# A change to a kernel

A Trainium2 kernel in raw Bass. Each change is traced through the code before it is run; then its result is given, and at the end why.

## The inputs

From the reference program:

~~~python
D_MODEL = 2048
BATCH = 1
SEQ = 256
DEPTH = 1
N_HEADS_MLA = 8
Q_LORA = 512
KV_LORA = 256
MLA_NOPE = 128
MLA_ROPE = 64
MLA_V = 128
MLA_QK = MLA_NOPE + MLA_ROPE
DIL_GROUPS = ((128, 1), (512, 4), (2048, 16))
N_DIL_GROUPS = len(DIL_GROUPS)
N_HEADS_DIL = 8
DIL_HEAD = 128
DIL_ROT = DIL_HEAD // 4
ROPE_THETA = 500000.0
D_FF = 5632
PLE_DIM = 256
EPS = 1e-6
Q_BLOCK = 128
NEG = -1e30
OFF_CQ = 0
OFF_CKV = OFF_CQ + Q_LORA
OFF_KR = OFF_CKV + KV_LORA
OFF_DIL = OFF_KR + MLA_ROPE
DIL_QKV = N_DIL_GROUPS * 3 * N_HEADS_DIL * DIL_HEAD
OFF_GATE = OFF_DIL + DIL_QKV
N_BRANCH = 2
D_IN = OFF_GATE + N_BRANCH * D_MODEL
kernel_name = "hybrid_mla_dilated_gated_macaron"
_drawn_inputs = setup_inputs
def setup_inputs(seed: int = 0) -> dict:
    key = jax.random.key(seed)
    ks = jax.random.split(key, 32)
    f32 = jnp.float32
    def nrm(k, shape, fan):
        return jax.random.normal(k, shape, f32) * fan ** -0.5
    def gain(k, shape):
        return 1.0 + 0.1 * jax.random.normal(k, shape, f32)
    Dp = DEPTH
    return {
        "x": jax.random.normal(ks[0], (BATCH, SEQ, D_MODEL), f32),
        "p": jax.random.normal(ks[1], (DEPTH, BATCH, SEQ, PLE_DIM), f32),
        "positions": jnp.arange(SEQ, dtype=jnp.int32)[None, :]
        + jax.random.randint(ks[2], (BATCH, 1), 0, 4096, dtype=jnp.int32),
        "g_ffn1": gain(ks[3], (Dp, D_MODEL)),
        "w1_gate": nrm(ks[4], (Dp, D_MODEL, D_FF), D_MODEL),
        "w1_up": nrm(ks[5], (Dp, D_MODEL, D_FF), D_MODEL),
        "w1_down": nrm(ks[6], (Dp, D_FF, D_MODEL), D_FF),
        "g_mix": gain(ks[7], (Dp, D_MODEL)),
        "w_in": nrm(ks[8], (Dp, D_MODEL, D_IN), D_MODEL),
        "g_cq": gain(ks[9], (Dp, Q_LORA)),
        "w_uq": nrm(ks[10], (Dp, Q_LORA, N_HEADS_MLA * MLA_QK), Q_LORA),
        "g_ckv": gain(ks[11], (Dp, KV_LORA)),
        "w_ukv": nrm(ks[12], (Dp, KV_LORA, N_HEADS_MLA * (MLA_NOPE + MLA_V)), KV_LORA),
        "g_q_mla": gain(ks[13], (Dp, MLA_QK)),
        "g_k_mla": gain(ks[14], (Dp, MLA_QK)),
        "g_q_dil": gain(ks[15], (Dp, N_DIL_GROUPS, DIL_HEAD)),
        "g_k_dil": gain(ks[16], (Dp, N_DIL_GROUPS, DIL_HEAD)),
        "w_br_mla": nrm(ks[17], (Dp, N_HEADS_MLA * MLA_V, D_MODEL), N_HEADS_MLA * MLA_V),
        "w_br_dil": nrm(ks[18], (Dp, N_HEADS_DIL * DIL_HEAD, D_MODEL), N_HEADS_DIL * DIL_HEAD),
        "w_o": nrm(ks[19], (Dp, D_MODEL, D_MODEL), D_MODEL),
        "g_ffn2": gain(ks[20], (Dp, D_MODEL)),
        "w2_gate": nrm(ks[21], (Dp, D_MODEL, D_FF), D_MODEL),
        "w2_up": nrm(ks[22], (Dp, D_MODEL, D_FF), D_MODEL),
        "w2_down": nrm(ks[23], (Dp, D_FF, D_MODEL), D_FF),
        "g_ple": gain(ks[24], (Dp, D_MODEL)),
        "w_ple_gate": nrm(ks[25], (Dp, D_MODEL, D_MODEL), D_MODEL),
        "w_ple_proj": nrm(ks[26], (Dp, PLE_DIM, D_MODEL), PLE_DIM),
    }
def setup_inputs(seed=0):
    import zlib
    import numpy as np
    out = dict(_drawn_inputs(seed))
    spreads = {}
    factors = {'g_cq': 6.361,
     'g_ckv': 4.235,
     'g_q_mla': 6.081,
     'g_k_mla': 6.695,
     'g_q_dil': 6.84,
     'g_k_dil': 7.211,
     'g_ple': 37.093,
     'g_ffn2': 3.411}
    for name, (base, spread) in spreads.items():
        noise = np.random.default_rng([zlib.crc32(name.encode()), seed]).standard_normal(out[name].shape)
        drawn = base * np.exp(spread * noise) if base else spread * noise
        out[name] = __import__('jax').numpy.asarray(drawn.astype(out[name].dtype))
    for name, factor in factors.items():
        out[name] = (out[name] * factor).astype(out[name].dtype)
    return out
~~~

## The kernel

This version passes the check below. Parts that the changes do not touch are left out, as marked.

~~~python
from contextlib import ExitStack
import concourse.bass as bass
from concourse import mybir
ALU = mybir.AluOpType
ACT = mybir.ActivationFunctionType
AX_X = mybir.AxisListType.X
F32 = mybir.dt.float32
F32R = mybir.dt.float32r
BF16 = mybir.dt.bfloat16
I32 = mybir.dt.int32
ds = bass.ds
P = 128
BANK = 512
SLOTS = 4
UNIT = 1024
EPS = 1e-6
PRIMED = 1
# ... lines 18 to 25 left out
        self.eng, self.sem, self.n, self.past = eng, sem, 0, 0
# ... lines 27 to 35 left out
def hybrid_layer(nc, out, x, p, positions, g_ffn1, w1_gate, w1_up, w1_down, g_mix, w_in, g_cq, w_uq,
# ... lines 37 to 39 left out
    _, S, D = x.shape
# ... lines 41 to 43 left out
    QK = g_q_mla.shape[1]
    GROUPS, HD = g_q_dil.shape[1:]
    NOPE = HD
    ROPE = QK - NOPE
    H = w_br_dil.shape[1] // HD
    ROT = HD // 4
    LAT = LQ + LKV + ROPE
    OFF_GATE = LAT + GROUPS * 3 * H * HD
    NF = inverse_frequencies.shape[1]
    T, KD, KF = S // P, D // P, FF // P
# ... lines 54 to 56 left out
    NG = LQ // P + LKV // P
    FFN_TURNS, FFN_BODY = FF // BANK, 2 * KD // 2
    MERGE_TURNS, MERGE_BODY = D // BANK, 2 * (KD // 2 + H // 2)
# ... lines 60 to 63 left out
    (U_GU1, U_DOWN1, U_LAT, U_V0, U_UQ, U_UKV, U_V1, U_QK, U_V2, U_MERGE, U_WO, U_GU2, U_DOWN2, U_PLE) = starts
    UNITS = sum(counts)
    DOWN_ORDER = (0, 1, 2, 11, 3, 4, 16, 5, 17, 6, 18, 7, 19, 8, 20, 9, 21, 10, 12, 13, 14, 15)
    DOWN_PAIRS = (11, 16, 17, 18, 19, 20, 21)
# ... lines 68 to 71 left out
    with ExitStack() as ctx:
        def sem(name):
            return ctx.enter_context(nc.semaphore(name))
        def sb(name, shape, dt=F32):
            return ctx.enter_context(nc.sbuf_tensor(name, shape, dt))
        ps = ctx.enter_context(nc.psum_tensor("ps", [P, 8, BANK], F32))
# ... lines 78 to 89 left out
        KB = 1024
# ... lines 91 to 93 left out
        def whole(name, where, shape, dt=F32):
            return nc.alloc_sbuf_tensor_at(name, shape, dt, offset=front + where)
        res = whole("res", 0, [P, T, D])
        hT = whole("hT", 16 * KB, [P, KD, 2, S], F32R)
        hTh, hTl = hT[:, :, 0, :], hT[:, :, 1, :]
# ... lines 99 to 101 left out
        def at(name, where, shape, dt=F32):
            size = 4
            for n in shape[1:]:
                size *= n
            assert where + size <= room, (name, where, size, room)
            return nc.alloc_sbuf_tensor_at(name, shape, dt, offset=base + where)
# ... lines 108 to 110 left out
        FH, FL = at("FH", 0, [P, 4, 3, P], F32R), at("FL", 6 * KB, [P, 4, 3, P], F32R)
        sums, ends = at("sums", 12 * KB, [P, 4, BANK]), at("ends", 20 * KB, [P, 4, BANK])
        TH, TL = at("TH", 28 * KB, [P, 4, BANK], F32R), at("TL", 36 * KB, [P, 4, BANK], F32R)
        whole_x, forms = at("whole_x", 28 * KB, [P, 3, 2, S]), at("forms", 36 * KB, [P, 4, 3, P])
# ... lines 115 to 117 left out
        for q in range(len(DOWN_PAIRS)):
            place, where = (at, 97 * KB) if q == 0 else (whole, 32 * KB + (q - 1) * 3 * KB) if q < 6 else (at, 92 * KB)
# ... lines 120 to 122 left out
        sg, gs = at("sg", 88 * KB, [P, T, BANK]), at("gs", 92 * KB, [P, T, BANK])
        junk = at("junk", 88 * KB, [P, UNIT])
        grow_1, grow_rest = at("grow_1", 16 * KB, [KD, P]), at("grow_rest", 17 * KB, [3 * KD + NG + 2, P])
        angle, turns, freq = (at(n, 96 * KB + 256 * j, [P, NF]) for j, n in enumerate(("angle", "turns", "freq")))
        pos_i, pos_f = at("pos_i", 96 * KB + 768, [P, T], I32), at("pos_f", 96 * KB + 800, [P, T])
        q_tok, kv_tok = at("q_tok", 0, [P, T, H * QK]), at("kv_tok", 16 * KB, [P, T, H * (NOPE + HD)])
        cTh, cTl = at("cTh", 32 * KB, [P, NG, S], F32R), at("cTl", 38 * KB, [P, NG, S], F32R)
        nT = at("nT", 32 * KB, [P, H, 2, S])
        rh = at("rh", 48 * KB, [P, T, 2, H, ROPE])
        rT = at("rT", 56 * KB, [P, 2, H // 2, S])
        sq = at("sq", 56 * KB, [P, H * QK])
        tmpA, tmpB = at("tmpA", 62 * KB, [P, H, ROPE // 2]), at("tmpB", 63 * KB, [P, H, ROPE // 2])
        k_rot = at("k_rot", 96 * KB, [P, T, ROPE])
        c_tok = at("c_tok", 88 * KB, [P, T, LAT])
        prob_m, pT_m = at("prob_m", 88 * KB, [P, 2, 2 * P]), at("pT_m", 90 * KB, [P, 2 * P])
        om = at("om", 0, [P, H, 2, S], F32R)
        omh, oml = om[:, :, 0, :], om[:, :, 1, :]
        qT, kT = at("qT", 16 * KB, [P, H, GROUPS, S]), at("kT", 40 * KB, [P, H, GROUPS, S])
        vd = at("vd", 64 * KB, [P, GROUPS, T * UNIT])
        tok = at("tok", 88 * KB, [P, T, UNIT])
        ropeA, ropeB = (at(n, 96 * KB + 512 * j, [P, H, ROT // 2]) for j, n in enumerate(("ropeA", "ropeB")))
        prob_d, pT_d = at("prob_d", 88 * KB, [P, 2, 6 * P]), at("pT_d", 94 * KB, [P, 6 * P])
        sg_first = at("sg_first", 97 * KB, [P, T, BANK])
        od = at("od", 16 * KB, [P, H, 2, S], F32R)
# ... lines 147 to 152 stand in the diff
        raw_in = [sem(f"raw_in{j}") for j in range(SLOTS)]
        hi_ready, lo_ready = sem("hi_ready"), sem("lo_ready")
        unit_done = sem("unit_done")
        x_first, x_in = sem("x_first"), [sem(f"x_in{j}") for j in range(4)]
        ident_in, row1_in, rows_in, consts_in, gains_in, p_in = (
            sem(n) for n in ("ident_in", "row1_in", "rows_in", "consts_in", "gains_in", "p_in"))
        ones_ready, gains_turned, gcol_ready, angles_ready, tables_ready = (
            sem(n) for n in ("ones_ready", "gains_turned", "gcol_ready", "angles_ready", "tables_ready"))
        ss_ready, var_ready, dev_ready, inv_ready = (sem(n) for n in ("ss_ready", "var_ready", "dev_ready", "inv_ready"))
        turned, tr_hi, tr_lo = sem("turned"), sem("tr_hi"), sem("tr_lo")
        sig_ready, am_ready, a_turned, a_raw, ah_ready, a_ready = (
            sem(n) for n in ("sig_ready", "am_ready", "a_turned", "a_raw", "ah_ready", "a_ready"))
        forms_raw, forms_hi, forms_ready, sums_ready, TH_ready, TL_ready, fast_done, p1_out, g1_free, ends_ready, ups_out, a_forms_raw, a_forms_hi, a_forms_ready, g1_out = (
            sem(n) for n in ("forms_raw", "forms_hi", "forms_ready", "sums_ready", "TH_ready", "TL_ready", "fast_done",
                             "p1_out", "g1_free", "ends_ready", "ups_out", "a_forms_raw", "a_forms_hi", "a_forms_ready", "g1_out"))
        res_ready = sem("res_ready")
        lat_tok, lat_ss, lat_var, lat_dev, lat_ready = (
            sem(n) for n in ("lat_tok", "lat_ss", "lat_var", "lat_dev", "lat_ready"))
        uq_tok, ukv_tok, uq_tok_1, ukv_tok_1 = (sem(n) for n in ("uq_tok", "ukv_tok", "uq_tok_1", "ukv_tok_1"))
        mla_sq, mla_var, mla_dev, mla_inv, mla_scaled, q_rotated, mla_ready, mla_turned, rT_q, rT_k, nT_even, nT_odd = (
            sem(n) for n in ("mla_sq", "mla_var", "mla_dev", "mla_inv", "mla_scaled", "q_rotated", "mla_ready",
                             "mla_turned", "rT_q", "rT_k", "nT_even", "nT_odd"))
        dil_tok, dil_sq, dil_ss, dil_var, dil_dev, dil_ready, dil_turned, dil_T, dil_v = (
            sem(n) for n in ("dil_tok", "dil_sq", "dil_ss", "dil_var", "dil_dev", "dil_ready", "dil_turned",
                             "dil_T", "dil_v"))
        score_done, masked, exp_done, prob_ready, prob_turned, pT_ready, pv_done, o_hi, o_lo = (
            sem(n) for n in ("score_done", "masked", "exp_done", "prob_ready", "prob_turned", "pT_ready",
# ... lines 180 to 185 stand in the diff
        dve_step = sem("dve_step")
        ssq = small[:, 0:4]
        var, dev, inv, nwt = (small[:, 4 + 2 * j:6 + 2 * j] for j in range(4))
        css, cvar, cdev, cinv, cnwt = (small[:, 12 + 4 * j:16 + 4 * j] for j in range(5))
        mss, mvar, mdev, minv, mnwt = (small[:, 32 + 32 * j:64 + 32 * j] for j in range(5))
        dss, dvar, ddev, dinv, dnwt = (small[:, 32 + 32 * j:48 + 32 * j] for j in range(5))
        s_max, s_bias, s_sum, s_inv = (small[:, 192 + 16 * j:208 + 16 * j] for j in range(4))
        kss_m = small[:, 10:12]
        FAST_TURNS, FAST_PAIRS = range(1, FFN_TURNS - 1), (1, 3, 5)
        def fast(n):
# ... lines 196 to 204 stand in the diff
            return K == KF and i < K and DOWN_ORDER[i // 2] in DOWN_PAIRS
        def fasts_down(r, half, i):
            return (r // 2) * FASTS + TURN_FASTS + half * len(DOWN_PAIRS) + DOWN_PAIRS.index(DOWN_ORDER[i // 2])
        def down_forms(r, c):
            return [(r // 2 * len(DOWN_PAIRS) + q, q, p) for q, p in enumerate(DOWN_PAIRS) if p // 2 == c]
        CHUNK_HIGHS = (4, 5, 6, 8, 9, 10, 12, 13)
        def left_blocks(K, k):
            if K == KF:
# ... lines 213 to 217 left out
        LAST = [(0, 0, BANK, 4), (0, BANK, UNIT, 5), (1, 0, BANK, 6), (1, BANK, BANK + S, 7), (1, BANK + S, UNIT, 0)]
# ... lines 219 to 222 left out
        def _(sp):
            def wide(n, j, w, k, c0, width=UNIT, waits=1):
                sp.wait_ge(lo_ready, n + waits - SLOTS)
                sp.dma_start(raw[:, j % SLOTS, 0:width], w[0, k * P:(k + 1) * P, ds(c0, width)])\
                  .then_inc(raw_in[j % SLOTS], 16)
            def square(n, j, w, k, c0, waits=1):
                if waits and not (isinstance(n, int) and n < SLOTS):
                    sp.wait_ge(lo_ready, n + waits - SLOTS)
                sp.dma_start(raw[:, j % SLOTS, :].rearrange("p (k c) -> p k c", k=2),
                             w[0, k * P:(k + 2) * P, ds(c0, BANK)].rearrange("(k p) c -> p k c", p=P))\
                  .then_inc(raw_in[j % SLOTS], 16)
            def load_x(quarter, c0=0, c1=BANK):
                landed = x_first if c1 == S else x_in[quarter]
                c0, c1 = quarter * BANK + c0, quarter * BANK + c1
                sp.dma_start(res[:, :, c0:c1], x[0, :, c0:c1].rearrange("(t p) c -> p t c", p=P))\
                  .then_inc(landed, 16)
            def load_gains():
                r0 = 0
                for g in (g_mix, g_ffn2, g_ple, g_cq, g_ckv, g_q_mla[:, 0:NOPE], g_k_mla[:, 0:NOPE]):
                    n = g.shape[1] // P
                    sp.dma_start(grow_rest[r0:r0 + n, :], g[0].rearrange("(k p) -> k p", p=P)).then_inc(rows_in, 16)
                    r0 += n
            def load_tables():
                sp.dma_start(freq[:, :], inverse_frequencies[0].partition_broadcast(P)).then_inc(consts_in, 16)
                with nc.allow_non_contiguous_dma(reason="256 positions"):
                    sp.dma_start(pos_i[:, :], positions[0].rearrange("(t p) -> p t", p=P)).then_inc(consts_in, 16)
                for dst, src in ((gq_mla, g_q_mla[0]), (gk_mla, g_k_mla[0])):
                    sp.dma_start(dst[:, :], src.partition_broadcast(P)).then_inc(gains_in, 16)
                for dst, src in ((gq_dil, g_q_dil[0]), (gk_dil, g_k_dil[0])):
                    sp.dma_start(dst[:, :, :], src.partition_broadcast(P)).then_inc(gains_in, 16)
# ... lines 253 to 269 left out
            def down(u0, w):
                for half in range(2):
                    for i in range(KF):
                        n, k, c0 = u0 + half * KF + i, place_in(KF, i), half * UNIT
                        waits = 2 if i % 2 == 0 and i >= SLOTS and fast_down(KF, i - SLOTS) else 1
                        if fast_down(KF, i):
                            square(n, i, w, k // 2 * 2, c0 + i % 2 * BANK, waits)
                        else:
                            wide(n, i, w, k, c0, UNIT, waits)
# ... lines 279 to 282 left out
            load_x(0, 0, S)
            gate_up(U_GU1, w1_gate, w1_up, 0)
            down(U_DOWN1, w1_down)
            for k in range(KD):
                wide(U_LAT + k, k, w_in, k, 0, LAT)
# ... lines 288 to 294 left out
            projection(U_V1, V_COLS + 3 * UNIT)
            projection(U_QK, Q_COLS)
            with sp.Fori(0, GROUPS - 1) as g:
                projection(U_QK + KD + g * (2 * KD), K_COLS + g * (3 * UNIT))
                projection(U_QK + 2 * KD + g * (2 * KD), Q_COLS + 3 * UNIT + g * (3 * UNIT))
            projection(U_QK + (2 * GROUPS - 1) * KD, K_COLS + (GROUPS - 1) * 3 * UNIT)
            projection(U_V2, V_COLS + (GROUPS - 1) * 3 * UNIT)
            j = 0
            for w, c0, K in ((w_in, OFF_GATE, KD), (w_in, OFF_GATE + D, KD), (w_br_mla, 0, H), (w_br_dil, 0, H)):
# ... lines 304 to 316 stand in the diff
            gate_up(U_GU2, w2_gate, w2_up, 1)
            down(U_DOWN2, w2_down)
            j = 0
            for h in range(2):
                for k in range(KD):
                    wide(U_PLE + j, j, w_ple_gate, k, h * UNIT)
                    j += 1
                for k in range(PLE // P):
                    wide(U_PLE + j, j, w_ple_proj, k, h * UNIT)
                    j += 1
            for t in range(T):
                sp.wait_ge(res_ready, PRIMED + 12 + t + 1)
                sp.dma_start(out[0, t * P:(t + 1) * P, 0:UNIT], res[:, t, 0:UNIT]).then_inc(out_done, 16)
            for n, (t, c0, c1, b) in enumerate(LAST):
                sp.wait_ge(out_ready, n + 1)
                sp.dma_start(out[0, t * P:(t + 1) * P, UNIT + c0:UNIT + c1], res[:, t, UNIT + c0:UNIT + c1])\
                  .then_inc(out_done, 16)
            sp.wait_ge(out_done, (T + len(LAST)) * 16)
        @block.gpsimd
        def _(pool):
            for s in (a_ready, res_ready, dil_turned, dil_T, dil_ready, m_ready, mprod_ready):
                pool.sem_inc(s, PRIMED)
            pool.memset(ones[:, :], 1.0).then_inc(ones_ready, 1)
        @block.tensor
        def _(pe):
# ... lines 342 to 349 left out
            def wide_unit(n, j, k, hi, lo, b0, width, K):
# ... lines 351 to 353 left out
                mm.then_inc(unit_done, 1)
            def square_unit(n, j, k, hi, lo, b0, K):
                pe.wait_ge(lo_ready, n + 1)
                s = j % SLOTS
                for t in range(T):
                    for kk in range(2):
                        xh, xl = (a[:, k + kk, t * P:(t + 1) * P] for a in (hi, lo))
                        c = slice(kk * BANK, (kk + 1) * BANK)
                        first, last = k + kk == 0, k + kk == K - 1
                        pe.matmul(ps[:, b0 + t, :], xh, wh[:, s, c], start=first, stop=False)
                        pe.matmul(ps[:, b0 + t, :], xh, wl[:, s, c], start=False, stop=False)
                        mm = pe.matmul(ps[:, b0 + t, :], xl, wh[:, s, c], start=False, stop=last)
                mm.then_inc(unit_done, 1)
            def turn_blocks(src, b0, done):
                for c in range(BANK // P):
                    for t in range(T):
                        c0 = (c % 2) * S + t * P
# ... lines 371 to 421 left out
            def fast_turn(u0, f, m):
                u, b0, b1 = u0 + m * FFN_BODY, free_bank(m), free_bank(m + 1)
# ... lines 424 to 427 left out
                for p in range(KD // 2):
# ... lines 429 to 438 left out
                    if p in FAST_PAIRS:
                        q = FAST_PAIRS.index(p)
                        forms = [(FH[:, a, q, :], FL[:, a, q, :]) for a in range(4)]
# ... lines 442 to 446 left out
            def fast_pair(n, j, p, hi, lo, forms, sum_hi, sum_lo, first, last, b0, c12, c21, b1, count):
                s, s1, ka, kb = j % SLOTS, (j + 1) % SLOTS, 2 * p, 2 * p + 1
                def product(bank, x, w, start, stop):
                    (xh, xl), (yh, yl) = x, w
                    pe.matmul(ps[:, bank, :], xh, yh, start=start, stop=False)
                    pe.matmul(ps[:, bank, :], xh, yl, start=False, stop=False)
                    return pe.matmul(ps[:, bank, :], xl, yh, start=False, stop=stop)
                def block(k, t):
                    return hi[:, k, t * P:(t + 1) * P], lo[:, k, t * P:(t + 1) * P]
                def weights(slot, c):
                    return wh[:, slot, c * BANK:(c + 1) * BANK], wl[:, slot, c * BANK:(c + 1) * BANK]
                S1, S3, S2, S4 = forms
                T1, T3, T2, T4 = ((sum_hi[:, a, :], sum_lo[:, a, :]) for a in range(4))
                pe.wait_ge(lo_ready, n + 1)
                product(b0, block(kb, 0), weights(s, 1), False, False)
                product(b1, block(ka, 0), weights(s, 0), first, last).then_inc(unit_done, 1)
                pe.wait_ge(lo_ready, n + 2)
                product(c12, S4, weights(s1, 1), False, False).then_inc(unit_done, 1)
                pe.wait_ge(TL_ready, 2 * count + 1)
                product(b1 + 2, S3, T3, first, last)
                product(b1 + 3, S1, T1, first, last)
                pe.wait_ge(TL_ready, 2 * count + 2)
                product(b1 + 1, S2, T2, first, last)
                product(c21, block(kb, 1), T4, False, False).then_inc(fast_done, 1)
# ... lines 471 to 582 left out
            def turn_heads(heads):
                for h in heads:
                    b, c0 = 4 + h % 4, h * (NOPE + HD)
# ... lines 586 to 597 left out
            for k in range(KD):
                if k == 10:
# ... lines 600 to 602 left out
                    for a in range(2):
                        for h2 in range(H // 2):
                            for t in range(T):
                                c0 = (h2 % 2) * S + t * P
# ... lines 607 to 624 left out
            def mla_values(h, t, m):
                c0 = h * (NOPE + HD) + NOPE
# ... lines 627 to 633 left out
            def qk_pass(s, a, u0, at_last=None):
                for k in range(KD):
                    if k == KD - 1 and at_last:
                        at_last()
                    if k == 11:
                        pe.wait_ge(dil_ready, PRIMED + 2 * s)
                        for h in range(H):
                            for t in range(T):
                                c0 = (4 - 4 * a) * BANK + h * S + t * P
# ... lines 643 to 646 left out
            with pe.Fori(0, GROUPS - 1) as g:
                pe.wait_ge(dil_T, PRIMED + 4 * g)
                qk_pass(2 * g + 1, 1, U_QK + KD + g * (2 * KD))
                pe.wait_ge(dil_T, PRIMED + 4 * g + 2)
                qk_pass(2 * g + 2, 0, U_QK + 2 * KD + g * (2 * KD))
            last = 2 * GROUPS - 1
            pe.wait_ge(dil_T, PRIMED + 2 * last - 2)
# ... lines 654 to 661 left out
            def first_scores():
                pe.wait_ge(dil_T, PRIMED + 4 * GROUPS)
                score(len(items), 0, dil_scores, 4)
            pe.wait_ge(dil_T, PRIMED + 2 * last)
            qk_pass(last + 1, 0, U_V2, first_scores)
            def first_gates(u):
# ... lines 668 to 670 left out
                    pe.wait_ge(gate_out, 1)
                square_unit(U_MERGE + u, u, 2 * (u % (KD // 2)), hTh, hTl, 2, KD)
            attention(len(items), dil_scores, dil_values, GROUPS, prob_d, pT_d, 4, 6, 0, first_gates)
            j = KD
            pe.wait_ge(masked, 2 * len(items))
            pe.wait_ge(pT_ready, 2 * len(items))
            for part, (hi, lo) in enumerate(((omh, oml), (odh, odl))):
                if part:
                    pe.wait_ge(o_lo, 2 * len(items))
# ... lines 680 to 705 stand in the diff
            down(U_DOWN2, aTh, aTl, KF, 3, a_ready, FFN_TURNS, lambda: last_a(1))
            j = 0
            for h in range(2):
                if h:
                    pe.wait_ge(psig_ready, 2)
                for k in range(KD):
                    if h == 0:
                        entry(3, k)
                        if k % 2 == 0:
                            pe.wait_ge(tr_lo, 2 * PAIRS[3] + k + 2)
                        if k == 10:
                            pe.wait_ge(p_in, 16)
                            pe.wait_ge(tr_lo, 2 * PAIRS[3] + KD)
                            for t in range(T):
                                for c in range(PLE // P):
                                    mm = pe.transpose(ps[:, 5, c * S + t * P:c * S + (t + 1) * P],
                                                      p_tok[:, t, c * P:(c + 1) * P], ident[:, :])
                            mm.then_inc(p_turned, 1)
                    wide_unit(U_PLE + j, j, k, hTh, hTl, 0, UNIT, KD)
# ... lines 725 to 745 left out
        def _(act):
# ... lines 747 to 757 left out
            def ahead(n, j):
                split(n + SLOTS, j)
# ... lines 760 to 762 left out
            def high(dst, g0, before, pairs, b0):
                for n, p in enumerate(pairs):
                    act.wait_ge(turned, before + p + 1)
                    for s in range(2):
                        k = 2 * p + s
                        act.activation(dst[:, k, :], ps[:, b0 + n, s * S:(s + 1) * S], ACT.Copy,
                                       scale=gcol[:, g0 + k:g0 + k + 1]).then_inc(tr_hi, 1)
# ... lines 770 to 792 left out
            def gate_up(u0, f):
                for n in range(FFN_TURNS * FFN_BODY):
                    m, v = divmod(n, FFN_BODY)
                    target = n + SLOTS
# ... lines 797 to 830 left out
            def half_split(n, j):
                s = j % SLOTS
                act.wait_ge(raw_in[s], 16 * (n // SLOTS + 1))
                act.wait_ge(unit_done, n - (SLOTS - 1))
                act.activation(wh[:, s, BANK:UNIT], raw[:, s, BANK:UNIT], ACT.Copy).then_inc(hi_ready, 1)
            def sums_high(count, src, dst):
                for a in range(2):
                    act.wait_ge(sums_ready, 2 * count + a + 1)
                    if count and a == 0:
                        act.wait_ge(fast_done, count)
                    act.activation(dst[:, 2 * a:2 * a + 2, :], src[:, 2 * a:2 * a + 2, :], ACT.Copy).then_inc(TH_ready, 1)
# ... lines 842 to 861 left out
            def turned_high(n, i, ready, dst, done):
                act.wait_ge(ready, n + 1)
                act.activation(dst[:, ds(i * 4, 4), :].rearrange("p k s -> p (k s)"), banks(6, UNIT), ACT.Copy)\
                   .then_inc(done, 1)
# ... lines 866 to 950 left out
            for t in range(T):
                for a, (c0, c1) in enumerate(((0, LQ), (LQ, LQ + LKV), (LQ + LKV, LAT))):
                    total = css[:, 2 * t + a:2 * t + a + 1] if a < 2 else kss_m[:, t:t + 1]
                    src = flat[:, 2 * t * BANK + c0:2 * t * BANK + c1]
# ... lines 955 to 973 left out
            for k in range(KD):
# ... lines 975 to 984 left out
                if k in (3, 4, 5, 6):
# ... lines 986 to 988 left out
                    for h in range(H):
                        c = (a * T + t) * H + h
                        src, step = ((q_tok, QK), (kv_tok, NOPE + HD))[a]
                        v = src[:, t, h * step:h * step + NOPE]
                        last = act.activation(v, v, ACT.Copy, scale=minv[:, c:c + 1])
# ... lines 994 to 998 left out
                if k in (11, 13):
                    for h in range((k - 11) * 2, (k - 11) * 2 + 4, 2):
                        act.wait_ge(mla_turned, 2 + h + 1)
                        for a in range(2):
                            ins = act.activation(nT[:, h, a, :], ps[:, 4 + h % 4, a * S:(a + 1) * S], ACT.Copy,
                                                 scale=gcol[:, 4 * KD + NG + a:4 * KD + NG + a + 1])
# ... lines 1005 to 1016 left out
            def follow(s, a, g, k):
                if k == 2:
                    root(dvar, ddev, dil_var, s + 1, dil_dev)
                if k == 11:
                    act.wait_ge(dil_turned, PRIMED + s + 1)
# ... lines 1022 to 1036 left out
            last = 2 * GROUPS - 1
# ... lines 1038 to 1041 left out
            for k in range(KD):
# ... lines 1043 to 1046 left out
                follow(last, 1, GROUPS - 1, k)
                if k == KD - 2:
                    exp(len(items), 0, prob_d, GROUPS, SCALE_DIL)
            def first_gates(u):
                ahead(U_MERGE + u, u)
                if u == KD // 2 - 1:
                    act.wait_ge(unit_done, U_MERGE + KD // 2)
                    for t in range(T):
                        last = act.activation(sg_first[:, t, :], ps[:, 2 + t, :], ACT.Copy, scale=inv[:, t:t + 1])
                    last.then_inc(gate_out, 1)
            attention(len(items), prob_d, pT_d, odh, GROUPS, SCALE_DIL, 6, 0, first_gates)
            def gate(b0, units, products):
                act.wait_ge(unit_done, units)
                act.wait_ge(mprod_ready, products)
                for t in range(T):
                    last = act.activation(sg[:, t, :], ps[:, b0 + t, :], ACT.Sigmoid, scale=inv[:, t:t + 1])
                last.then_inc(msig_ready, 1)
            act.wait_ge(gate_out, 1)
            act.activation(sg_first[:, :, :], sg_first[:, :, :], ACT.Sigmoid).then_inc(msig_ready, 1)
            for j in range(KD, MERGE_BODY):
                ahead(U_MERGE + j, j)
# ... lines 1068 to 1083 stand in the diff
            act.wait_ge(unit_done, U_PLE)
            act.dma_start(p_tok[:, :, :], p[0, 0].rearrange("(t p) c -> p t c", p=P)).then_inc(p_in, 16)
            j = 0
            for h in range(2):
                for k in range(KD + PLE // P):
                    if U_PLE + j + SLOTS < UNITS:
                        ahead(U_PLE + j, j)
                    if h == 0:
                        entry(3, k)
                    if h == 0 and k == 10:
                        act.wait_ge(p_turned, 1)
                        act.activation(pTh[:, :, :], ps[:, 5, :].rearrange("p (k s) -> p k s", s=S), ACT.Copy).then_inc(p_hi, 1)
                    if k == KD - 1:
                        act.wait_ge(unit_done, U_PLE + j + 1)
                        if h == 0:
                            act.wait_ge(inv_ready, 4)
                        for t in range(T):
                            if h:
                                act.wait_ge(res_ready, PRIMED + 12 + t + 1)
                            act.activation(sgp[:, t, :], banks(2 * t, UNIT), ACT.Sigmoid, scale=inv[:, t:t + 1])\
# ... lines 1104 to 1106 left out
        def _(dve):
            chain = Chain(dve, dve_step)
            def split(n, j):
                dve.wait_ge(hi_ready, n + 1)
                dve.tensor_tensor(wl[:, j % SLOTS, :], raw[:, j % SLOTS, :], wh[:, j % SLOTS, :].bitcast(F32),
                                  ALU.subtract).then_inc(lo_ready, 1)
            def ahead(n, j):
                split(n + SLOTS, j)
# ... lines 1115 to 1120 left out
            def rest(dst, hi, g0, before, pairs, b0):
                for n, p in enumerate(pairs):
                    dve.wait_ge(tr_hi, 2 * (before + p) + 2)
                    for s in range(2):
                        k = 2 * p + s
                        dve.scalar_tensor_tensor(out=dst[:, k, :], in0=ps[:, b0 + n, s * S:(s + 1) * S],
                                                 scalar=gcol[:, g0 + k:g0 + k + 1], in1=hi[:, k, :].bitcast(F32),
                                                 op0=ALU.mult, op1=ALU.subtract).then_inc(tr_lo, 1)
# ... lines 1129 to 1138 left out
            def gate_up(u0, f):
                for n in range(FFN_TURNS * FFN_BODY):
                    m, v = divmod(n, FFN_BODY)
                    target = n + SLOTS
# ... lines 1143 to 1168 left out
            def make_forms(f, step):
                hi, lo = (hT[:, 0:3 * KD // 4, a, :].rearrange("p (q k) s -> p q k s", k=4)[:, :, 2:4, :].bitcast(F32)
                          for a in range(2))
                A11, A12 = (whole_x[:, :, k, 0:P] for k in range(2))
                A21, A22 = (whole_x[:, :, k, P:S] for k in range(2))
                S1, S3, S2, S4 = (forms[:, a, :, :] for a in range(4))
# ... lines 1175 to 1187 left out
            def half_split(n, j):
                s = j % SLOTS
                dve.wait_ge(hi_ready, n + 1)
                dve.tensor_tensor(wl[:, s, BANK:UNIT], raw[:, s, BANK:UNIT], wh[:, s, BANK:UNIT].bitcast(F32),
                                  ALU.subtract).then_inc(lo_ready, 1)
            def sums_of(n, s, count, dst, free, halves):
                if count:
                    dve.wait_ge(free, halves * count)
                dve.wait_ge(raw_in[s + 1], 16 * (n // SLOTS + 1))
                B11_B12 = raw[:, s:s + 2, 0:BANK]
                B12_B22 = raw[:, s + 1, :].rearrange("p (a c) -> p a c", a=2)
                dve.tensor_tensor(dst[:, 0:2, :], B12_B22, B11_B12, ALU.subtract).then_inc(sums_ready, 1)
                dve.wait_ge(sums_ready, 2 * count + 1)
                chain(dve.tensor_tensor(dst[:, 2, :], raw[:, s + 1, BANK:UNIT], dst[:, 0, :], ALU.subtract))
                dve.tensor_tensor(dst[:, 3, :], raw[:, s, BANK:UNIT], dst[:, 2, :], ALU.subtract).then_inc(sums_ready, 1)
            def sums_rest(count, src, hi, dst):
                for a in range(2):
                    dve.wait_ge(TH_ready, 2 * count + a + 1)
                    dve.tensor_tensor(dst[:, 2 * a:2 * a + 2, :], src[:, 2 * a:2 * a + 2, :],
                                      hi[:, 2 * a:2 * a + 2, :].bitcast(F32), ALU.subtract).then_inc(TL_ready, 1)
            def first_ends(f, m):
# ... lines 1209 to 1211 left out
                both = ends[:, 3, :].unsqueeze(1).to_broadcast([P, 2, BANK])
                chain(dve.tensor_tensor(ends[:, 1:3, :], ps[:, b1 + 2:b1 + 4, :], both, ALU.add))
                dve.tensor_tensor(ends[:, 3, :], ps[:, b1 + 3, :], ends[:, 1, :], ALU.add).then_inc(g1_free, 1)
            def turn_ends(units, m):
                dve.wait_ge(unit_done, units)
                b0 = free_bank(m)
# ... lines 1218 to 1231 left out
            def chunk_forms(f, i):
                for count, q, p in down_forms(2 * f + 1, i):
# ... lines 1234 to 1236 left out
                    A11, A21, A12, A22 = (aR[:, 2 * p + k, t * P:(t + 1) * P] for k in range(2) for t in range(T))
                    S1, S3, S2 = (forms_d[q][:, a, :] for a in range(3))
# ... lines 1239 to 1271 left out
            def turned_rest(n, i, ready, dst, hi, done):
                dve.wait_ge(ready, n + 1)
                block = (dst[:, ds(i * 4, 4), :], hi[:, ds(i * 4, 4), :])
                lo, hi = (b.rearrange("p k s -> p (k s)") for b in block)
                dve.tensor_tensor(lo, banks(6, UNIT), hi.bitcast(F32), ALU.subtract).then_inc(done, 1)
# ... lines 1277 to 1468 left out
            def follow(s, a, g, k):
# ... lines 1470 to 1479 left out
                for t in range(T):
# ... lines 1481 to 1487 left out
                    if k == 4 + 2 * t:
# ... lines 1489 to 1491 left out
                        dve.wait_ge(dil_ready, PRIMED + 2 * s + t)
# ... lines 1493 to 1506 left out
            last = 2 * GROUPS - 1
            for k in range(KD):
                ahead(U_QK + last * KD + k, k)
                follow(last - 1, 0, GROUPS - 1, k)
            for k in range(KD):
                if k == KD - 1:
                    v_tile(GROUPS - 1, 0)
                if k < KD - 1:
                    ahead(U_V2 + k, k)
                follow(last, 1, GROUPS - 1, k)
# ... lines 1517 to 1519 left out
            attention(len(items), prob_d, dil_mask, odl, odh, GROUPS, SCALE_DIL, 4, 0,
                      lambda u: ahead(U_MERGE + u, u))
            def product(n, b0, src, dst, units):
                dve.wait_ge(msig_ready, n)
                dve.wait_ge(unit_done, units)
                both = "p t c -> p (t c)"
                dve.tensor_tensor(dst[:, :, :].rearrange(both), banks(b0, UNIT), src[:, :, :].rearrange(both), ALU.mult)\
                   .then_inc(mprod_ready, 1)
# ... lines 1528 to 1554 stand in the diff
            j = 0
            for h in range(2):
                for k in range(KD + PLE // P):
                    if U_PLE + j + SLOTS < UNITS:
                        ahead(U_PLE + j, j)
                    if h == 0:
                        entry(3, k)
                    if h == 0 and k == 10:
                        dve.wait_ge(p_hi, 1)
                        dve.tensor_tensor(pTl[:, :, :], ps[:, 5, :].rearrange("p (k s) -> p k s", s=S),
                                          pTh[:, :, :].bitcast(F32), ALU.subtract).then_inc(p_lo, 1)
                    j += 1
                if h == 0:
                    dve.wait_ge(unit_done, U_PLE + j)
                    for t in range(T):
                        dve.wait_ge(psig_ready, t + 1)
                        part, dst = sgp[:, t, :], res[:, t, 0:UNIT]
                        dve.tensor_tensor(part, part, banks(4 + 2 * t, UNIT), ALU.mult).then_inc(psig_used, 1)
                        dve.wait_ge(psig_used, t + 1)
                        dve.tensor_tensor(dst, dst, part, ALU.add).then_inc(res_ready, 1)
            for n, (t, c0, c1, b) in enumerate(LAST):
                dve.wait_ge(last_done, n + 1)
                dve.wait_ge(psig_ready, T + t + 1)
                part, dst = sgp[:, t, c0:c1], res[:, t, UNIT + c0:UNIT + c1]
# ... lines 1579 to 1581 left out
                dve.tensor_tensor(dst, dst, part, ALU.add).then_inc(out_ready, 1)
# ... lines 1583 to 1586 left out
    P, NEG, THETA = 128, -1e30, 500000.0
# ... lines 1588 to 1616 left out
~~~

## The check

Each version is built for the chip and then run in the instruction-level simulator with its race detector on. The run must end, and the outputs must be finite and agree with the reference within bounds. A version can fail by a data race, a semaphore race, a deadlock, NaN or inf, wrong values, a read of memory that it has not written, or a refusal by the build. The simulator fills memory that was never written with NaN and refuses most reads of bytes that still belong to an earlier tile. The race detector takes semaphore waits and drains, with what follows from them, as order. Queue order serves between TensorE's matmuls and transposes, except in the row-tile case below; on another engine it does not order a compute instruction's write after an earlier compute instruction's read, whatever the distance. It also counts as data races, when nothing orders them, two engines on one PSUM bank and 32-partition quadrant, reads included; two matmuls from different row tiles of one tiling mode into one bank and quadrant; and two Pool instructions in which different Q7 cores both read or both write the same 16 partitions, the cores being counted from each operand's start partition. A wait on an engine's compute instruction covers its earlier compute instructions. Most reads of SBUF or PSUM bytes last written under another tensor's name are refused, padding included.

## Change 1, to the kernel above

~~~diff
--- before.py
+++ after.py
@@ -147,6 +147,12 @@
         odh, odl = od[:, :, 0, :], od[:, :, 1, :]
         mTh, mTl = at("mTh", 48 * KB, [P, KD, S], F32R), at("mTl", 64 * KB, [P, KD, S], F32R)
         am = at("am", 80 * KB, [P, T, BANK])
+        ends_m = at("ends_m", 84 * KB, [P, 4, BANK])
+        TH_m, TL_m = at("TH_m", 32 * KB, [P, 4, BANK], F32R), at("TL_m", 40 * KB, [P, 4, BANK], F32R)
+        sums_m = at("sums_m", 40 * KB, [P, 4, BANK])
+        whole_m, forms_m = at("whole_m", 32 * KB, [P, 3, 2, S]), at("forms_m", 40 * KB, [P, 4, 3, P])
+        FH_m = at("FH_m", 96 * KB, [P, 4, 3, P], F32R)
+        FL_m = [at(f"FL_m{a}", where * KB, [P, 2, 3, P], F32R) for a, where in enumerate((60, 76))]
         sgp = at("sgp", 0, [P, T, UNIT])
         p_tok = at("p_tok", 16 * KB, [P, T, PLE])
         pTh, pTl = at("pTh", 18 * KB, [P, PLE // P, S], F32R), at("pTl", 20 * KB, [P, PLE // P, S], F32R)
@@ -180,6 +186,8 @@
                              "pv_done", "o_hi", "o_lo"))
         gate_out, msig_ready, mprod_ready, m_sum, m_turned, mh_ready, m_ready = (
             sem(n) for n in ("gate_out", "msig_ready", "mprod_ready", "m_sum", "m_turned", "mh_ready", "m_ready"))
+        m_forms_raw, m_forms_hi, m_forms_ready, m_p1_out, m_g1_free, m_ends = (
+            sem(n) for n in ("m_forms_raw", "m_forms_hi", "m_forms_ready", "m_p1_out", "m_g1_free", "m_ends"))
         p_turned, p_hi, p_lo, psig_ready, psig_used, last_done, last_used, out_ready, out_done = (
             sem(n) for n in ("p_turned", "p_hi", "p_lo", "psig_ready", "psig_used", "last_done", "last_used",
                              "out_ready", "out_done"))
@@ -196,9 +204,17 @@
             m, v = divmod(n, FFN_BODY)
             return n < FFN_TURNS * FFN_BODY and m in FAST_TURNS and v // 2 in FAST_PAIRS
         TURN_FASTS = len(FAST_TURNS) * len(FAST_PAIRS)
-        FASTS = TURN_FASTS + 2 * len(DOWN_PAIRS)
+        FFN_FASTS = TURN_FASTS + 2 * len(DOWN_PAIRS)
+        MERGE_PAIRS, GATES = (2, 4, 6), 2 * (KD // 2)
+        FASTS = FFN_FASTS + (MERGE_TURNS - 1) * len(MERGE_PAIRS)
         def fasts(f, m, index=0):
             return f * FASTS + (m - 1) * len(FAST_PAIRS) + index
+        def fast_merge(n):
+            i, v = divmod(n - U_MERGE, MERGE_BODY)
+            return 1 <= i < MERGE_TURNS and v < GATES and v // 2 in MERGE_PAIRS
+        def fasts_merge(n):
+            i, v = divmod(n - U_MERGE, MERGE_BODY)
+            return FFN_FASTS + (i - 1) * len(MERGE_PAIRS) + MERGE_PAIRS.index(v // 2)
         def place_in(K, i):
             return 2 * DOWN_ORDER[i // 2] + i % 2 if K == KF else i
         def fast_down(K, i):
@@ -304,13 +320,15 @@
                 for k in range(0, K, 2):
                     square(U_MERGE + j, j, w, k, c0)
                     j += 1
-            with sp.Fori(1, MERGE_TURNS) as i:
-                j = 0
-                for w, c0, K in ((w_in, OFF_GATE, KD), (w_br_mla, 0, H), (w_in, OFF_GATE + D, KD), (w_br_dil, 0, H)):
-                    for k in range(0, K, 2):
-                        waits = 2 if j == KD // 2 - 1 else 0 if j == KD // 2 else 1
-                        square(U_MERGE + i * MERGE_BODY + j, j, w, k, c0 + i * BANK, waits)
-                        j += 1
+            for i in range(1, MERGE_TURNS):
+                for v in range(GATES):
+                    n = U_MERGE + i * MERGE_BODY + v
+                    square(n, v, w_in, v // 2 * 2, OFF_GATE + v % 2 * D + i * BANK,
+                           2 if fast_merge(n - SLOTS) and n % 2 == 0 else 1)
+                for part, w in enumerate((w_br_mla, w_br_dil)):
+                    for k in range(0, H, 2):
+                        v = GATES + part * (H // 2) + k // 2
+                        square(U_MERGE + i * MERGE_BODY + v, v, w, k, i * BANK)
             with sp.Fori(0, 2) as i:
                 for k in range(KD):
                     wide(U_WO + i * KD + k, k, w_o, k, i * UNIT)
@@ -680,26 +698,35 @@
                 for k in range(0, H, 2):
                     square_unit(U_MERGE + j, j, k, hi, lo, 4 + 2 * part, H)
                     j += 1
-            with pe.Fori(1, MERGE_TURNS) as i:
-                j = 0
-                for part, (src, K, b0) in enumerate(((hT, KD, 0), (om, H, 4), (hT, KD, 2), (od, H, 6))):
-                    if part == 0:
-                        pe.wait_ge(msig_ready, 2 * i - 1)
-                    if part == 1:
-                        pe.wait_ge(mprod_ready, PRIMED + 2 * i - 1)
-                    if part == 2:
-                        pe.wait_ge(msig_ready, 2 * i)
-                    if part == 3:
+            for i in range(1, MERGE_TURNS):
+                u = U_MERGE + i * MERGE_BODY
+                if i == 1:
+                    pe.wait_ge(msig_ready, 2)
+                else:
+                    pe.wait_ge(m_ends, 2 * (i - 1))
+                for p in range(KD // 2):
+                    if p == MERGE_PAIRS[0]:
+                        pe.wait_ge(m_forms_ready, 1)
                         pe.wait_ge(mprod_ready, PRIMED + 2 * i)
                         pe.wait_ge(m_ready, PRIMED + i)
-                    for k in range(0, K, 2):
-                        if part == 1 and k == 0:
+                    if p in MERGE_PAIRS:
+                        q = MERGE_PAIRS.index(p)
+                        forms = [(FH_m[:, a, q, :], FL_m[a // 2][:, a % 2, q, :]) for a in range(4)]
+                        fast_pair(u + 2 * p, 2 * p, p, hTh, hTl, forms, TH_m, TL_m, q == 0, q == len(MERGE_PAIRS) - 1,
+                                  0, 2, 1, 4, fasts_merge(u + 2 * p))
+                    else:
+                        square_unit(u + 2 * p, 2 * p, 2 * p, hTh, hTl, 0, KD)
+                        if p == 0:
                             pe.wait_ge(m_sum, i)
                             pe.wait_ge(m_ready, PRIMED + i - 1)
                             turn_blocks(gs, 6, m_turned)
-                        square_unit(U_MERGE + i * MERGE_BODY + j, j, k, src[:, :, 0, :], src[:, :, 1, :], b0, K)
-                        j += 1
-            pe.wait_ge(msig_ready, 2 * MERGE_TURNS)
+                        square_unit(u + 2 * p + 1, 2 * p + 1, 2 * p, hTh, hTl, 2, KD)
+                pe.wait_ge(m_g1_free, i)
+                for part, (hi, lo) in enumerate(((omh, oml), (odh, odl))):
+                    for k in range(0, H, 2):
+                        v = GATES + part * (H // 2) + k // 2
+                        square_unit(u + v, v, k, hi, lo, 4 + 2 * part, H)
+            pe.wait_ge(m_ends, 2 * (MERGE_TURNS - 1))
             down(U_WO, mTh, mTl, KD, 2, m_ready, 0, last_m)
             gate_up(U_GU2, 1)
             pe.wait_ge(sig_ready, 2 * T * FFN_TURNS)
@@ -1068,16 +1095,32 @@
                 if j == KD:
                     act.wait_ge(prob_turned, 2 * len(items))
                     gate(2, U_MERGE + KD, PRIMED)
-            with act.Fori(0, MERGE_TURNS - 1) as i:
-                for j in range(MERGE_BODY):
-                    n = U_MERGE + MERGE_BODY + i * MERGE_BODY + j
-                    ahead(n, j)
-                    if j == KD // 2 - 1:
-                        gate(0, n + 1, PRIMED + 2 * i + 2)
-                    if j == KD // 2:
-                        turned_high(i, i, m_turned, mTh, mh_ready)
-                    if j == MERGE_BODY // 2 + KD // 2 - 1:
-                        gate(2, n + 1, PRIMED + 2 * i + 3)
+                if j == MERGE_BODY - 4:
+                    act.wait_ge(m_forms_raw, 1)
+                    act.wait_ge(mprod_ready, PRIMED + 1)
+                    act.activation(FH_m[:, :, :, :], forms_m[:, :, :, :], ACT.Copy).then_inc(m_forms_hi, 1)
+            for i in range(1, MERGE_TURNS):
+                for v in range(MERGE_BODY):
+                    n = U_MERGE + i * MERGE_BODY + v
+                    target = n + SLOTS
+                    if fast_merge(target) and target % 2:
+                        half_split(target, target)
+                        sums_high(fasts_merge(target), sums_m, TH_m)
+                    else:
+                        ahead(n, v)
+                    if v == 0:
+                        turned_high(i - 1, i - 1, m_turned, mTh, mh_ready)
+                    if v == 2 * MERGE_PAIRS[-1] + 1:
+                        act.wait_ge(fast_done, fasts_merge(n) + 1)
+                        act.wait_ge(mprod_ready, PRIMED + 2 * i)
+                        act.activation(ends_m[:, 0, :], ps[:, 4, :], ACT.Copy).then_inc(m_p1_out, 1)
+                    if v == GATES + 1:
+                        for a in range(2):
+                            act.wait_ge(m_ends, 2 * (i - 1) + a + 1)
+                            for t in range(T):
+                                last = act.activation(ends_m[:, 2 * a + t, :], ends_m[:, 2 * a + t, :], ACT.Sigmoid,
+                                                      scale=inv[:, t:t + 1])
+                            last.then_inc(msig_ready, 1)
             down(U_WO, KD, 2, last_m)
             gate_up(U_GU2, 1)
             down(U_DOWN2, KF, 3, lambda k: last_a(1, k))
@@ -1528,27 +1571,70 @@
             def merged(i):
                 dve.wait_ge(mprod_ready, PRIMED + 2 * i + 2)
                 dve.tensor_tensor(gs[:, :, :], gs[:, :, :], am[:, :, :], ALU.add).then_inc(m_sum, 1)
+            def merge_forms(step):
+                hi, lo = (hT[:, 4:KD, a, :].rearrange("p (q k) s -> p q k s", k=4)[:, :, 0:2, :].bitcast(F32)
+                          for a in range(2))
+                A11, A12 = (whole_m[:, :, k, 0:P] for k in range(2))
+                A21, A22 = (whole_m[:, :, k, P:S] for k in range(2))
+                S1, S3, S2, S4 = (forms_m[:, a, :, :] for a in range(4))
+                if step == 0:
+                    chain(dve.tensor_tensor(whole_m[:, :, :, :], hi, lo, ALU.add))
+                if step == 1:
+                    chain(dve.tensor_tensor(S1, A21, A22, ALU.add))
+                    dve.tensor_tensor(S3, A11, A21, ALU.subtract)
+                if step == 2:
+                    chain(dve.tensor_tensor(S2, S1, A11, ALU.subtract))
+                    dve.tensor_tensor(S4, A12, S2, ALU.subtract).then_inc(m_forms_raw, 1)
+                if step == 5:
+                    dve.wait_ge(m_forms_hi, 1)
+                    for a in range(2):
+                        low = dve.tensor_tensor(FL_m[a][:, :, :, :], forms_m[:, 2 * a:2 * a + 2, :, :],
+                                                FH_m[:, 2 * a:2 * a + 2, :, :].bitcast(F32), ALU.subtract)
+                    low.then_inc(m_forms_ready, 1)
+            def first_ends_m(i):
+                dve.wait_ge(m_p1_out, i)
+                chain(dve.tensor_tensor(ends_m[:, 3, :], ps[:, 5, :], ends_m[:, 0, :], ALU.add))
+                both = ends_m[:, 3, :].unsqueeze(1).to_broadcast([P, 2, BANK])
+                chain(dve.tensor_tensor(ends_m[:, 1:3, :], ps[:, 6:8, :], both, ALU.add))
+                dve.tensor_tensor(ends_m[:, 3, :], ps[:, 7, :], ends_m[:, 1, :], ALU.add).then_inc(m_g1_free, 1)
+            def turn_ends_m(units):
+                dve.wait_ge(unit_done, units)
+                for a in range(2):
+                    dve.tensor_tensor(ends_m[:, 2 * a:2 * a + 2, :], ps[:, 2 * a:2 * a + 2, :],
+                                      ends_m[:, 2 * a:2 * a + 2, :], ALU.add).then_inc(m_ends, 1)
             for j in range(KD, MERGE_BODY):
+                if j == MERGE_BODY - 1:
+                    product(2, 6, sg, am, U_MERGE + j + 1)
+                    merged(0)
                 ahead(U_MERGE + j, j)
+                merge_forms(j - KD)
                 if j == KD + H // 2 - 1:
                     dve.wait_ge(pv_done, 2 * len(items))
                     dve.wait_ge(prob_turned, 2 * len(items))
                     product(1, 4, sg_first, gs, U_MERGE + j + 1)
-                if j == MERGE_BODY - 1:
-                    product(2, 6, sg, am, U_MERGE + j + 1)
-            merged(0)
-            with dve.Fori(0, MERGE_TURNS - 1) as i:
-                for j in range(MERGE_BODY):
-                    n = U_MERGE + MERGE_BODY + i * MERGE_BODY + j
-                    ahead(n, j)
-                    if j == KD // 2:
-                        turned_rest(i, i, mh_ready, mTl, mTh, m_ready)
-                    if j == MERGE_BODY // 2 - 1:
-                        dve.wait_ge(m_turned, i + 1)
-                        product(2 * i + 3, 4, sg, gs, n + 1)
-                    if j == MERGE_BODY - 1:
-                        product(2 * i + 4, 6, sg, am, n + 1)
-                merged(i + 1)
+            for i in range(1, MERGE_TURNS):
+                for v in range(MERGE_BODY):
+                    n = U_MERGE + i * MERGE_BODY + v
+                    target = n + SLOTS
+                    if v == MERGE_BODY - 1:
+                        product(2 * i + 2, 6, ends_m[:, 2:4, :], am, n + 1)
+                        merged(i)
+                    if fast_merge(target) and target % 2:
+                        half_split(target, target)
+                        sums_rest(fasts_merge(target), sums_m, TH_m, TL_m)
+                    else:
+                        ahead(n, v)
+                    if v == 0:
+                        turned_rest(i - 1, i - 1, mh_ready, mTl, mTh, m_ready)
+                    if fast_merge(target) and target % 2 == 0:
+                        sums_of(target + 1, target % SLOTS, fasts_merge(target), sums_m, fast_done, 1)
+                    if v == 2 * MERGE_PAIRS[-1] + 1:
+                        first_ends_m(i)
+                    if v == GATES:
+                        turn_ends_m(n)
+                    if v == GATES + H // 2 - 1:
+                        dve.wait_ge(m_turned, i)
+                        product(2 * i + 1, 4, ends_m[:, 0:2, :], gs, n + 1)
             down(U_WO, KD, 2, 1.0, last_m)
             gate_up(U_GU2, 1)
             down(U_DOWN2, KF, 3, 0.5, lambda k: last_a(1, k))
~~~

### Trace

**Step 1: the hunks.**
- Buffers: `ends_m` 84–92 KiB, `TH_m` 32–40, `TL_m` and `sums_m` both 40–48, `whole_m` 32–38, `forms_m` 40–46, `FH_m` 96–102, `FL_m` 60–63 and 76–79.
- Semaphores: six new `m_*` ones.
- Counts: `FASTS` grows by 3 turns × 3 pairs. `fast_merge` and `fasts_merge` are new.
- SP: the merge loop is unrolled. Gate units alternate between the two gates, then come the branch units with default waits.
- PE: gates go to banks 0–3, fast products to 4–7, then branches to 4–7.
- ACT: `FH_m`, `half_split`, `sums_high`, the copy of bank 4, and the sigmoid in `ends_m`.
- DVE: `merge_forms`, `sums_of`, `sums_rest`, `first_ends_m`, `turn_ends_m`, and moved products.

**Step 2: sizes.** KD = 16, H = 8, MERGE_BODY = 24, GATES = 16. Fast v values are 4, 5, 8, 9, 12, 13 in turns 1 to 3. `target % SLOTS` needs U_MERGE to be a multiple of 4. The old `square(U_MERGE + j, j, ...)` with per-slot counts of the form `16 * (n // SLOTS + 1)` needs the same, so this agrees.

**Step 3: algebra.** Is the recombination right? S1 = A21+A22, S3 = A11−A21, S2 = S1−A11, S4 = A12−S2. T1 = B12−B11, T3 = B22−B12, T2 = B22−T1, T4 = B21−T2. Bank 4 holds P1, 5 holds S2T2, 6 holds S3T3, 7 holds S1T1. `ends_m[3]` = P1+S2T2, then `ends_m[1]` adds S3T3, `ends_m[2]` adds S1T1, and the final `[3]` = `[1]`+S1T1. These match banks 1, 2 and 3 (t1 of gate 0, t0 of gate 1, t1 of gate 1). `hT[:, 4:KD]` with `[0:2]` of each four gives k = 4, 5, 8, 9, 12, 13, which are pairs 2, 4, 6. The values are right.

**Step 4: aliases at the start.** `whole_m` and `forms_m` cover `qT` and `kT`. The first write is at j = 16, after `ahead(U_MERGE + 16)`, whose `hi_ready` follows an ACT split. On the form in `half_split` that split waits for unit 16, which PE issues after attention (the body of the plain `split` on ACT is left out). `FH_m` covers `sg_first` (97–101). ACT waits `mprod_ready, PRIMED + 1`, after product 1 read it. `FL_m` sits in blocks 12–14 of `mTh` and `mTl`. Turns 1 to 3 write blocks 0–11 only, and the last block needs transposes that follow every fast pair on PE. Whether 102 KiB fits `room` rests on left-out lines.

**Step 5: `sums_m` under `TL_m`.** Does the in-place low part clobber a needed sum? `sums_rest` half a waits `TH_ready`, so ACT has read that half. The chained third sum has completed, and the fourth is behind the second `sums_ready`. The next `sums_of` waits `fast_done` ≥ count, after PE's last read of TL. It closes there.

**Step 6: PSUM.** Turn 1 starts on banks 0–3 after `msig_ready` 2, later turns after `m_ends` 2(i−1). Banks 6 and 7 take the transposes after `m_sum` i, and the fast products wait `m_ready, PRIMED + i` and `mprod_ready, PRIMED + 2 * i`. ACT copies bank 4 after `fast_done`, DVE reads 5–7 after `m_p1_out`, and branches wait `m_g1_free`. No two engines meet in a bank.

**Step 7: `ends_m`.** `turn_ends_m` reads `ends_m[:, 3, :]`, written unchained in `first_ends_m`. Is that ordered? Its own wait is for 16 gate units, which PE finishes before waiting `m_g1_free`. But at v = 16 `ahead(n, v)` comes first. The awaited hi part follows unit 16 (again on the form shown in `half_split`), and that unit comes after `m_g1_free`. This orders it. The overlap with `sg` is covered by `mprod_ready, PRIMED + 2 * i` before ACT's write.

**Step 8: progress.** DVE at v = 13 releases PE, and at v = 16 gives `m_ends`. ACT takes them at v = 17 and raises `msig_ready` to 2i+2. DVE needs 2i+1 at v = 19 and 2i+2 at v = 23. Product 2i+2 waits for unit 23, whose split was issued at v = 19. No cycle appears.

**Step 9: reuse of `raw` in the gate units.** At v = 4 DVE runs `ahead` for target 8, which raises `lo_ready` for unit 8, and only then `sums_of` for units 8 and 9, reading `raw[:, s:s + 2, 0:BANK]` and `raw[:, s, BANK:UNIT]` of slot 0. The lo increment of unit 8 therefore does not say that slot 0 is free. That of unit 9, from `half_split` after the sums, does. SP's gate loop honours this: v = 8 and v = 12 pass 2 through `2 if fast_merge(n - SLOTS) and n % 2 == 0`, so v = 12 waits for units 8 and 9.

**Step 10: reuse by the branch units.** The last fast pair is 12, 13, in slots 0 and 1. Its slot 0 is next loaded by v = 16, outside the gate loop: `square(U_MERGE + i * MERGE_BODY + v, v, w, k, i * BANK)`, with `waits=1`. In turn 1, with base u = U_MERGE+24, SP waits `lo_ready` ≥ u+16+1−4 = u+13, which counts units 0 to 12. DVE at v = 8 does `ahead` (target 12: `lo_ready` becomes u+13), then `sums_of(target + 1, 0, ...)`. Its first subtraction reads slots 0 and 1, and its last reads `raw[:, 0, BANK:UNIT]`. All of these come after the increment that frees SP.

**Step 11: does anything else hold SP back?** SP's preceding square, v = 15, waited only for u+12. `sums_of` waits `fast_done` and `raw_in[1]`, which delay the reader further. The increment that would cover the reads is unit 13's, value u+14, and SP does not wait for it until v = 17. A wait on unit 12's split covers DVE's earlier instructions, not later ones. So the DMA write of `w_br_mla` rows into `raw[:, 0, :]` is unordered with DVE's reads of the gate weights. It recurs in turns 2 and 3.

**Step 12: slot 1.** v = 17 waits u+14, after `half_split` of 13 and all the sums. That one is ordered.

**Step 13: weighing.** Algebra, banks, aliases and progress hold on the printed lines. The space total cannot be formed. The missing order at v = 16 exists on every schedule, first in merge turn 1. DVE waits there for earlier fast products while SP is already free, so the DMA can really overlap the reads. The forecast is a data race on slot 0 of `raw`, between SP's first branch load and DVE's `sums_of` for pair 6.

Verdict before the run: it fails with a data race (chance of passing: 5 in 100).

### Result

The version failed with a data race.

~~~text
RaceCondition: Single-core race (core 0)
READ(raw_51) without proper synchronization with prior op WRITE(raw_51) that updates raw_in0 to 1920, but this READ only waited on raw_in0 >= 1904. The prior op is SDMA packets on HWDGE queue of SP (qSPDynamicHW) engines 0,1,2,3,4,5,6,7,8,9,10,11,12,13,14,15 (#496 on engine 0).
Prior Instruction I-1252 :  SP DMACopy wait:S[lo_ready]>=473 out=[dt.float32@raw_51_set:[[4096, 128], [512, 2], [1, 512]]] in=[dt.float32@in_w_br_mla_set+512:[[2048, 128], [262144, 2], [1, 512]]] queue=qSPDynamicHW mode=Copy oob_is_err=True cce_op=AluOpType.bypass single_packet=False ant_dge_precooked=True  update:S[raw_in0]+=16
Current Instruction I-20663 : DVE TensorTensor wait:S[raw_in1]>=1904 out=[dt.float32@sums_m_131_set:[[2048, 128], [1, 1024]]] in=[dt.float32@raw_51_set+1024:[[4096, 128], [1, 1024]], dt.float32@raw_51_set:[[4096, 128], [1024, 2], [1, 512]]] op=AluOpType.subtract  update:S[sums_ready]++1
~~~

## Trying a fix

Step 10 found it. With u = 460, SP's `w_br_mla` write of unit 476 waits `lo_ready` >= 473 and takes `raw_in0` to 1920, while the first subtraction in `sums_of` is covered to 1904. The repair must make that load wait for unit 473's split.

~~~diff
--- before.py
+++ after.py
@@ -329,5 +329,6 @@
                     for k in range(0, H, 2):
                         v = GATES + part * (H // 2) + k // 2
-                        square(U_MERGE + i * MERGE_BODY + v, v, w, k, i * BANK)
+                        n = U_MERGE + i * MERGE_BODY + v
+                        square(n, v, w, k, i * BANK, 2 if fast_merge(n - SLOTS) and n % 2 == 0 else 1)
             with sp.Fori(0, 2) as i:
                 for k in range(KD):
~~~

Only v = 16 of each merge turn changes: it now waits for `lo_ready` >= u+14, raised by `half_split` of unit 13 after every read in `sums_of`. That split needs unit 13's load, already issued, and earlier fast products, none of which needs unit 16, so no cycle appears. Other branch units keep one wait. Counts and space stay the same. The remaining risk is a second fault hidden by this race, perhaps in left-out lines. Chance of passing: 91 in 100.

The patched version passed the check.

The run confirms that the race on slot 0 of `raw` is gone and that no second fault shows in the simulator; the patched version was not run on a chip. The patch cures the fault. It gives up the overlap of the `v = 16` load with the sums and with unit 13's `half_split`. A wait on the second `sums_ready` increment of pair 6, before that load, would serve too.

## Why change 1 failed

The rule comes from the code and the race check: a split's increment covers earlier DVE work, not the later sums. Before the change the merge turns had no `sums_of`, so a slot's split was DVE's last read of it and the default `waits=1` was enough.

A chip could be harmed: the DMA runs on its own queue and, by the Trainium skill's overview, engines synchronise only through semaphores, so the sums can mix `w_br_mla` rows into gate weights (not run).

The trace in hindsight. Steps 9 to 11 decided it, and the message bears them out. Step 12 holds as well.

The result settles the doubt of step 2, since `U_MERGE` = 460 − 24 = 436 is a multiple of 4, and shows that the build accepts the layout, including the space total that step 4 left open. The pass of the patched version supports steps 3 to 8 in the simulator. Steps 4 and 7 rested on the left-out body of ACT's `split`, taken to wait like `half_split`.

To carry over. When a change adds a later read of a ring slot after the increment that frees it, recount the wait of every load that reuses the slot, including the first load of the next section, written in another loop.
